# Expert-index hand-off moved from Pool to the Vector engine, and earlier release of the filter-window slot before the transforms

A Trainium2 kernel in raw Bass, reviewed for correctness before it was run.

## The reference

~~~python
import math
import jax, jax.numpy as jnp
from jax import lax
import numpy as np
D_MODEL = 1024
BATCH = 1
SEQ = 128
DEPTH = 2
DEC_BATCH = 1
DEC_SEQ = 512
PAST_LEN = 128
GRID_W = 64
CHUNK = 128
EPS = 1e-6
A_WIDTH = 256
A_GROUPS = 4
B_WIDTH = 256
CONV_W = 3
FILTER_EMB = 33
FILTER_HIDDEN = 64
FILTER_FAST_DECAY = 0.3
FILTER_SLOW_DECAY = 1.5
FILTER_TARGET = 1e-2
MLA_HEADS = 8
Q_RANK = 256
KV_RANK = 128
NOPE_DIM = 64
ROPE_DIM = 32
V_DIM = 64
ROPE_BASE = 10000.0
GATE_COLS = 3 * D_MODEL
A_COLS = 2 * A_WIDTH
B_COLS = 3 * B_WIDTH
C_COLS = Q_RANK + KV_RANK + ROPE_DIM
IN_COLS = GATE_COLS + A_COLS + B_COLS + C_COLS
PEER_HEADS = 8
N_KEYS = 128
N_EXPERTS = N_KEYS * N_KEYS
PEER_KEY_DIM = 256
PEER_TOPK = 16
PEER_BLOCK = 128
kernel_name = 'hybrid_gmlp_hyena_mla_peer_diffusion_step'
def rms_norm(x, g):
    xf = x.astype(jnp.float32)
    y = xf * lax.rsqrt(jnp.mean(xf * xf, axis=-1, keepdims=True) + EPS)
    return (y * g.astype(jnp.float32)).astype(x.dtype)
def axial_rope_tables(n_tokens, dtype):
    rows = n_tokens // GRID_W
    row = jnp.broadcast_to(jnp.arange(rows)[:, None], (rows, GRID_W)).reshape(-1)
    col = jnp.broadcast_to(jnp.arange(GRID_W)[None, :], (rows, GRID_W)).reshape(-1)
    quarter = ROPE_DIM // 4
    inv_freq = ROPE_BASE ** (-jnp.arange(quarter, dtype=jnp.float32) / quarter)
    ang = jnp.stack([row, col], axis=-1).astype(jnp.float32)[:, :, None] * inv_freq
    return jnp.cos(ang).astype(dtype), jnp.sin(ang).astype(dtype)
def apply_axial_rope(x, cos, sin):
    xr = x.reshape(x.shape[:-1] + (2, 2, ROPE_DIM // 4))
    x1, x2 = xr[..., 0, :], xr[..., 1, :]
    out = jnp.stack([x1 * cos - x2 * sin, x2 * cos + x1 * sin], axis=-2)
    return out.reshape(x.shape)
def chunk_gating_mlp(z, w_s, b_s):
    bsz, L, _ = z.shape
    z = jax.nn.gelu(z)
    u, v = jnp.split(z, 2, axis=-1)
    v = v.reshape(bsz, L // CHUNK, CHUNK, A_GROUPS, A_WIDTH // A_GROUPS)
    mixed = jnp.einsum('gpq,bnqgc->bnpgc', w_s, v) + b_s.T[:, :, None]
    return u * mixed.reshape(bsz, L, A_WIDTH)
def short_conv(z, w, b):
    L = z.shape[1]
    pad = CONV_W // 2
    zp = jnp.pad(z, ((0, 0), (pad, CONV_W - 1 - pad), (0, 0)))
    out = b
    for k in range(CONV_W):
        out = out + zp[:, k:k + L] * w[k]
    return out
def hyena_filter(L, w1, b1, w2, b2, w3):
    f32 = jnp.float32
    t = jnp.linspace(0.0, 1.0, L, dtype=f32)[:, None]
    bands = (FILTER_EMB - 1) // 2
    f = jnp.linspace(1e-4, bands - 1, bands, dtype=f32)
    w = 2.0 * math.pi * jnp.arange(L, dtype=f32)[:, None] / L
    z = jnp.concatenate([t, jnp.cos(f * w), -jnp.sin(f * w)], axis=-1)
    h = jnp.sin(z @ w1.astype(f32) + b1.astype(f32))
    h = jnp.sin(h @ w2.astype(f32) + b2.astype(f32))
    h = (h @ w3.astype(f32)).reshape(L, 2, B_WIDTH)
    deltas = jnp.abs(jnp.linspace(math.log(FILTER_TARGET) / FILTER_FAST_DECAY,
                                  math.log(FILTER_TARGET) / FILTER_SLOW_DECAY, B_WIDTH, dtype=f32))
    h = h * jnp.exp(-t * deltas)[:, None, :]
    fwd, bwd = h[:, 0], h[:, 1]
    return jnp.concatenate([fwd, jnp.zeros((1, B_WIDTH), f32), bwd[:0:-1]], axis=0)
def long_conv(u, h_circ, skip):
    L = u.shape[1]
    uf = u.astype(jnp.float32)
    U = jnp.fft.rfft(uf, n=2 * L, axis=1)
    Hf = jnp.fft.rfft(h_circ, n=2 * L, axis=0)
    y = jnp.fft.irfft(U * Hf[None], n=2 * L, axis=1)[:, :L]
    return (y + uf * skip.astype(jnp.float32)).astype(u.dtype)
def hyena_branch(z, conv_w, conv_b, w1, b1, w2, b2, w3, skip):
    z = short_conv(z, conv_w, conv_b)
    x0, x1, v = jnp.split(z, 3, axis=-1)
    h_circ = hyena_filter(z.shape[1], w1, b1, w2, b2, w3)
    return x0 * long_conv(x1 * v, h_circ, skip)
def latent_attention(q_lat, q_pe, ckv, kpe):
    bsz, Lq, H, _ = q_lat.shape
    nb = Lq // CHUNK
    scale = (NOPE_DIM + ROPE_DIM) ** -0.5
    def to_blocks(a):
        return jnp.moveaxis(a.reshape((bsz, nb, CHUNK) + a.shape[2:]), 1, 0)
    def block(args):
        ql, qp = args
        s = (jnp.einsum('bqhc,bkc->bhqk', ql, ckv) + jnp.einsum('bqhr,bkr->bhqk', qp, kpe)).astype(jnp.float32) * scale
        p = jax.nn.softmax(s, axis=-1).astype(ckv.dtype)
        return jnp.einsum('bhqk,bkc->bqhc', p, ckv)
    o = lax.map(block, (to_blocks(q_lat), to_blocks(q_pe)))
    return jnp.moveaxis(o, 0, 1).reshape(bsz, Lq, H, KV_RANK)
def peer_ffn(h, w_q, sub_keys, u_tab, v_tab):
    bsz, L, D = h.shape
    tok = h.reshape(-1, D)
    T = tok.shape[0]
    q = (tok @ w_q).reshape(T, PEER_HEADS, 2, PEER_KEY_DIM // 2)
    s = jnp.einsum('thsk,snk->thsn', q, sub_keys).astype(jnp.float32)
    sv, si = lax.top_k(s, PEER_TOPK)
    cand_s = (sv[..., 0, :, None] + sv[..., 1, None, :]).reshape(T, PEER_HEADS, PEER_TOPK * PEER_TOPK)
    cand_i = (si[..., 0, :, None] * N_KEYS + si[..., 1, None, :]).reshape(T, PEER_HEADS, PEER_TOPK * PEER_TOPK)
    top_s, top_pos = lax.top_k(cand_s, PEER_TOPK)
    idx = jnp.take_along_axis(cand_i, top_pos, axis=-1)
    g = jax.nn.softmax(top_s, axis=-1).astype(h.dtype)
    nb = T // PEER_BLOCK
    def block(args):
        tb, ib, gb = args
        a = jax.nn.gelu(jnp.einsum('tkd,td->tk', jnp.take(u_tab, ib, axis=0), tb))
        return jnp.einsum('tk,tkd->td', gb * a, jnp.take(v_tab, ib, axis=0))
    out = lax.map(block, (tok.reshape(nb, PEER_BLOCK, D),
                          idx.reshape(nb, PEER_BLOCK, PEER_HEADS * PEER_TOPK),
                          g.reshape(nb, PEER_BLOCK, PEER_HEADS * PEER_TOPK)))
    return out.reshape(bsz, L, D)
def trunk_layer(x, cond, lp, ctx_kv, rope):
    bsz, L, _ = x.shape
    mod = jax.nn.silu(cond) @ lp['w_ada'] + lp['b_ada']
    sh1, sc1, g1, sh2, sc2, g2 = jnp.split(mod[:, None, :], 6, axis=-1)
    h = rms_norm(x, lp['norm1']) * (1.0 + sc1) + sh1
    proj = h @ lp['w_in']
    c0 = GATE_COLS
    c1 = c0 + A_COLS
    c2 = c1 + B_COLS
    c3 = c2 + Q_RANK
    c4 = c3 + KV_RANK
    gates, za, zb, zq, zkv, kpe = jnp.split(proj, [c0, c1, c2, c3, c4], axis=-1)
    ya = chunk_gating_mlp(za, lp['a_ws'], lp['a_bs'])
    yb = hyena_branch(zb, lp['b_conv_w'], lp['b_conv_b'], lp['b_filt_w1'], lp['b_filt_b1'],
                      lp['b_filt_w2'], lp['b_filt_b2'], lp['b_filt_w3'], lp['b_skip'])
    q = (rms_norm(zq, lp['q_norm']) @ lp['w_uq']).reshape(bsz, L, MLA_HEADS, NOPE_DIM + ROPE_DIM)
    q_nope, q_pe = q[..., :NOPE_DIM], q[..., NOPE_DIM:]
    ckv = rms_norm(zkv, lp['kv_norm'])
    own_ckv, own_kpe = ckv, kpe
    if rope is not None:
        cos, sin = rope
        q_pe = apply_axial_rope(q_pe, cos[:, None], sin[:, None])
        kpe = apply_axial_rope(kpe, cos, sin)
    if ctx_kv is not None:
        ckv = jnp.concatenate([ckv, ctx_kv[0]], axis=1)
        kpe = jnp.concatenate([kpe, ctx_kv[1]], axis=1)
    q_lat = jnp.einsum('blhn,chn->blhc', q_nope, lp['w_uk'])
    o_lat = latent_attention(q_lat, q_pe, ckv, kpe)
    yc = jnp.einsum('blhc,chv->blhv', o_lat, lp['w_uv']).reshape(bsz, L, MLA_HEADS * V_DIM)
    ga, gb, gc = jnp.split(jax.nn.sigmoid(gates), 3, axis=-1)
    merged = ga * (ya @ lp['w_branch_a']) + gb * (yb @ lp['w_branch_b']) + gc * (yc @ lp['w_branch_c'])
    x = x + g1 * (merged @ lp['w_out'])
    h2 = rms_norm(x, lp['norm2']) * (1.0 + sc2) + sh2
    x = x + g2 * peer_ffn(h2, lp['peer_wq'], lp['peer_sub_keys'], lp['peer_u'], lp['peer_v'])
    return x, own_ckv, own_kpe
def setup_inputs(seed: int = 0) -> dict:
    key = jax.random.key(seed)
    ks = iter(jax.random.split(key, 48))
    D = D_MODEL
    def nrm(shape, scale):
        return jax.random.normal(next(ks), shape, jnp.float32) * scale
    return {
        'x_prompt': nrm((BATCH, SEQ, D), 1.0),
        'x_sample': nrm((DEC_BATCH, DEC_SEQ, D), 1.0),
        'cache_ckv': nrm((DEC_BATCH, DEPTH, PAST_LEN, KV_RANK), 1.0),
        'cache_kpe': nrm((DEC_BATCH, DEPTH, PAST_LEN, ROPE_DIM), 1.0),
        'c': nrm((DEC_BATCH, D), 1.0),
        'c_ctx': nrm((D,), 1.0),
        'w_ada': nrm((DEPTH, D, 6 * D), 0.5 * D ** -0.5),
        'b_ada': nrm((DEPTH, 6 * D), 0.02),
        'norm1': 1.0 + nrm((DEPTH, D), 0.02),
        'norm2': 1.0 + nrm((DEPTH, D), 0.02),
        'w_in': nrm((DEPTH, D, IN_COLS), D ** -0.5),
        'a_ws': nrm((DEPTH, A_GROUPS, CHUNK, CHUNK), CHUNK ** -0.5),
        'a_bs': 1.0 + nrm((DEPTH, A_GROUPS, CHUNK), 0.02),
        'b_conv_w': nrm((DEPTH, CONV_W, B_COLS), CONV_W ** -0.5),
        'b_conv_b': nrm((DEPTH, B_COLS), 0.02),
        'b_filt_w1': nrm((DEPTH, FILTER_EMB, FILTER_HIDDEN), FILTER_EMB ** -0.5),
        'b_filt_b1': nrm((DEPTH, FILTER_HIDDEN), 0.02),
        'b_filt_w2': nrm((DEPTH, FILTER_HIDDEN, FILTER_HIDDEN), FILTER_HIDDEN ** -0.5),
        'b_filt_b2': nrm((DEPTH, FILTER_HIDDEN), 0.02),
        'b_filt_w3': nrm((DEPTH, FILTER_HIDDEN, 2 * B_WIDTH), 0.05 * FILTER_HIDDEN ** -0.5),
        'b_skip': nrm((DEPTH, B_WIDTH), 0.1),
        'q_norm': 1.0 + nrm((DEPTH, Q_RANK), 0.02),
        'kv_norm': 1.0 + nrm((DEPTH, KV_RANK), 0.02),
        'w_uq': nrm((DEPTH, Q_RANK, MLA_HEADS * (NOPE_DIM + ROPE_DIM)), Q_RANK ** -0.5),
        'w_uk': nrm((DEPTH, KV_RANK, MLA_HEADS, NOPE_DIM), KV_RANK ** -0.5),
        'w_uv': nrm((DEPTH, KV_RANK, MLA_HEADS, V_DIM), KV_RANK ** -0.5),
        'w_branch_a': nrm((DEPTH, A_WIDTH, D), A_WIDTH ** -0.5),
        'w_branch_b': nrm((DEPTH, B_WIDTH, D), B_WIDTH ** -0.5),
        'w_branch_c': nrm((DEPTH, MLA_HEADS * V_DIM, D), (MLA_HEADS * V_DIM) ** -0.5),
        'w_out': nrm((DEPTH, D, D), D ** -0.5),
        'peer_wq': nrm((DEPTH, D, PEER_HEADS * PEER_KEY_DIM), D ** -0.5),
        'peer_sub_keys': nrm((DEPTH, 2, N_KEYS, PEER_KEY_DIM // 2), (PEER_KEY_DIM // 2) ** -0.5),
        'peer_u': nrm((DEPTH, N_EXPERTS, D), D ** -0.5),
        'peer_v': nrm((DEPTH, N_EXPERTS, D), PEER_HEADS ** -0.5),
        'final_norm': 1.0 + nrm((D,), 0.02),
    }
def reference(x_prompt, x_sample, cache_ckv, cache_kpe, c, c_ctx, w_ada, b_ada, norm1, norm2, w_in,
              a_ws, a_bs, b_conv_w, b_conv_b, b_filt_w1, b_filt_b1, b_filt_w2, b_filt_b2, b_filt_w3, b_skip,
              q_norm, kv_norm, w_uq, w_uk, w_uv, w_branch_a, w_branch_b, w_branch_c, w_out,
              peer_wq, peer_sub_keys, peer_u, peer_v, final_norm):
    rope = axial_rope_tables(x_sample.shape[1], x_sample.dtype)
    ctx_cond = c_ctx[None, :]
    xp, xs = x_prompt, x_sample
    new_ckv, new_kpe = [], []
    for l in range(DEPTH):
        lp = {
            'w_ada': w_ada[l], 'b_ada': b_ada[l], 'norm1': norm1[l], 'norm2': norm2[l], 'w_in': w_in[l],
            'a_ws': a_ws[l], 'a_bs': a_bs[l], 'b_conv_w': b_conv_w[l], 'b_conv_b': b_conv_b[l],
            'b_filt_w1': b_filt_w1[l], 'b_filt_b1': b_filt_b1[l], 'b_filt_w2': b_filt_w2[l],
            'b_filt_b2': b_filt_b2[l], 'b_filt_w3': b_filt_w3[l], 'b_skip': b_skip[l],
            'q_norm': q_norm[l], 'kv_norm': kv_norm[l], 'w_uq': w_uq[l], 'w_uk': w_uk[l], 'w_uv': w_uv[l],
            'w_branch_a': w_branch_a[l], 'w_branch_b': w_branch_b[l], 'w_branch_c': w_branch_c[l],
            'w_out': w_out[l], 'peer_wq': peer_wq[l], 'peer_sub_keys': peer_sub_keys[l],
            'peer_u': peer_u[l], 'peer_v': peer_v[l],
        }
        xp, ckv_l, kpe_l = trunk_layer(xp, ctx_cond, lp, None, None)
        new_ckv.append(ckv_l)
        new_kpe.append(kpe_l)
        xs, _, _ = trunk_layer(xs, c, lp, (cache_ckv[:, l], cache_kpe[:, l]), rope)
    y_prompt = rms_norm(xp, final_norm)
    y_sample = rms_norm(xs, final_norm)
    state_ckv = jnp.stack(new_ckv, axis=1)
    state_kpe = jnp.stack(new_kpe, axis=1)
    return (y_prompt, y_sample, state_ckv, state_kpe)
_drawn_inputs = setup_inputs
def setup_inputs(seed=0):
    import zlib
    import numpy as np
    out = dict(_drawn_inputs(seed))
    spreads = {}
    factors = {'cache_ckv': 6.235,
     'cache_kpe': 8.0,
     'norm1': 2.947,
     'norm2': 14.536,
     'a_bs': 8.0,
     'b_conv_b': 8.0,
     'b_filt_b1': 8.0,
     'b_filt_b2': 8.0,
     'q_norm': 8.0,
     'kv_norm': 8.954,
     'final_norm': 7.995}
    for name, (base, spread) in spreads.items():
        noise = np.random.default_rng([zlib.crc32(name.encode()), seed]).standard_normal(out[name].shape)
        drawn = base * np.exp(spread * noise) if base else spread * noise
        out[name] = __import__('jax').numpy.asarray(drawn.astype(out[name].dtype))
    for name, factor in factors.items():
        out[name] = (out[name] * factor).astype(out[name].dtype)
    return out
~~~

## The kernel before

This version passed the check below.

Parts that the change does not touch are left out, as marked.

~~~python
from contextlib import ExitStack
import concourse.bass as bass
from concourse import mybir
ALU = mybir.AluOpType
ACT = mybir.ActivationFunctionType
AX = mybir.AxisListType
F32 = mybir.dt.float32
U32 = mybir.dt.uint32
P = 128
D = 1024
KC = D // P
LAYERS = 2
SAMPLE, PROMPT, PAST = 512, 128, 128
T = SAMPLE + PROMPT
TILES = T // P
STILES = SAMPLE // P
EPS = 1e-6
A_W = B_W = 256
HEADS, NOPE, ROPE, VD = 8, 64, 32, 64
Q_RANK, KV_RANK = 256, 128
QH = NOPE + ROPE
SCALE = float(QH) ** -0.5
EMB, HID = 33, 64
PH, TOPK, NKEYS = 8, 16, 128
EXPERTS = PH * TOPK
COL_U = 3 * D
COL_V = COL_U + A_W
COL_B = COL_V + A_W
COL_Q = COL_B + 3 * B_W
COL_KV = COL_Q + Q_RANK
KV_COLS = KV_RANK + ROPE
SLOTS = 4
CW = 256
N_ADA = 6 * D // CW
CH_Q = N_ADA
CH_B = CH_Q + 4
CH_WIN = CH_B + 3
CH_DFT = CH_WIN + 1
CH_GATE = CH_DFT + 4
CH_OUT = CH_GATE + 4 * (D // CW)
CH_PQ = CH_OUT + D // CW
CHUNKS = CH_PQ + PH * 2 * P // CW
assert CHUNKS % SLOTS == 0 and CH_GATE % SLOTS == 0 and CH_PQ % SLOTS == 0
R_ADA, R_N1, R_N2, R_CW, R_CB, R_SK, R_QN, R_B1, R_B2 = 0, 48, 56, 64, 82, 88, 90, 92, 93
R_ALL = 94
C_ID, C_DFT, C_COS, C_SIN, C_PERM, C_WIN, C_Z = 0, 128, 640, 1152, 1664, 1792, 2304
C_IOTA = C_Z + T
C_Q = C_IOTA + 16
C_ALL = C_Q + T
ROWS_U, ROWS_V = 4, 4
LAST = EXPERTS - TOPK
H_TOK = 4
# ... lines 53 to 67 left out
PAIRS = HEADS * TILES
VALUES_LAG = TILES + 2
STEPS = PAIRS + VALUES_LAG + 2
# ... lines 71 to 83 left out
SIDE = side_table()
assert len(SIDE) == PAIRS + HEADS + HEADS // 2
TURN = turn_table()
TURNS = len(TURN)
FIRST_TURNS = TILES + 1
# ... lines 89 to 95 left out
def build(nc, x_prompt, x_sample, cache_ckv, cache_kpe, c, c_ctx, w_ada, b_ada, norm1, norm2, w_in,
# ... lines 97 to 100 left out
    with ExitStack() as ctx:
        def sb(name, shape, dt=F32):
            return ctx.enter_context(nc.sbuf_tensor(name, shape, dt))
        def sem(name):
            return ctx.enter_context(nc.semaphore(name))
# ... lines 106 to 143 left out
        ARENA = 2 * PH * T
# ... lines 145 to 209 left out
        ps = ctx.enter_context(nc.psum_tensor("ps", [P, 8 * 512], F32))
# ... lines 211 to 214 left out
        def acc(name):
            return accs[TURN[name] % 2]
        acc_full = [sem("acc_full0"), sem("acc_full1")]
        acc_free = [sem("acc_free0"), sem("acc_free1")]
# ... lines 219 to 223 left out
        PARAM_DMAS = 25
# ... lines 225 to 227 left out
        branch_in = signal("branch_in", 16 * 3 * (D // CW))
        w_free = signal("w_free", CHUNKS, SLOTS)
        par_ready = signal("par_ready", 1)
        turned_ready = signal("turned_ready", 1)
# ... lines 232 to 242 left out
        sin_ready = signal("sin_ready", 2)
        taps_ready = signal("taps_ready", 1)
        spec_ready = signal("spec_ready", TILES)
        yf_ready = signal("yf_ready", 1)
# ... lines 247 to 259 left out
        exp_ready = signal("exp_ready", PAIRS)
        prob_ready = signal("prob_ready", PAIRS)
        values_full = signal("values_full", HEADS)
        ol_ready = signal("ol_ready", HEADS)
        yc_ready = signal("yc_ready", HEADS // 2)
        sig_ready = signal("sig_ready", 3 * KC)
        merged_credit = signal("merged_credit", 3 * KC + 2)
        merged_ready = signal("merged_ready", 3 * KC)
        xmix_ready = signal("xmix_ready", KC)
        pq_ready = signal("pq_ready", 2 * PH)
        soft_in = signal("soft_in", TILES)
        soft_exp = signal("soft_exp", TILES)
        sel_ready = signal("sel_ready", TILES)
        idx_taken = signal("idx_taken", TILES)
        tok_ready = signal("tok_ready", TILES)
        stage_ready = signal("stage_ready", 3 * (TILES - 1))
        y_full = signal("y_full", TILES)
        rows_u_in = [signal(f"rows_u_in{s}", 16 * TILES * EXPERTS // ROWS_U) for s in range(ROWS_U)]
        rows_v_in = [signal(f"rows_v_in{s}", 16 * TILES * EXPERTS // ROWS_V) for s in range(ROWS_V)]
        rows_u_free = signal("rows_u_free", TILES * EXPERTS, ROWS_U)
        rows_v_free = signal("rows_v_free", TILES * EXPERTS, ROWS_V)
        dots_ready = signal("dots_ready", TILES * PH)
        acts_ready = signal("acts_ready", TILES * PH)
        diag_ready = signal("diag_ready", TILES * PH)
        ytok_ready = signal("ytok_ready", TILES)
        x_done = signal("x_done", TILES)
        fin_ready = sem("fin_ready")
        yrow_ready = sem("yrow_ready")
        y_out = sem("y_out")
        passed = {"pe": sem("passed_pe"), "dve": sem("passed_dve"), "pool": sem("passed_pool"),
                  "sp": sem("passed_sp")}
        def carry_waits(eng, name):
            eng.sem_inc(passed[name], 1)
        block = ctx.enter_context(nc.Block())
        @block.sync
        def _(sp):
# ... lines 296 to 298 left out
            sp.dma_start(cond_rows[2 * KC:, :], final_norm.rearrange("(k p) -> k p", p=P)).then_inc(x_in, 16)
            sp.dma_start(x_rows[:, 0:STILES, :], x_sample[0].rearrange("(j p) d -> p j d", p=P)).then_inc(x_in, 16)
            sp.dma_start(x_rows[:, STILES, :], x_prompt[0]).then_inc(x_in, 16)
            def load(l, n, src, more=0):
                slot = n % SLOTS
                k, cols = src.shape[1], src.shape[2]
                sp.wait_ge(w_free.sem, l * CHUNKS + n + more + 1)
                sp.dma_start(ring[:, slot, 0:k * cols].rearrange("p (k n) -> p k n", k=k), src)\
                    .then_inc(w_in_slot[slot].sem, 16)
            def cols_of(w, l, start, n=CW):
                return w[l, :, bass.ds(start, n)].rearrange("(k p) n -> p k n", p=P)
            with sp.Fori(0, LAYERS) as l:
                with sp.Fori(0, N_ADA // SLOTS) as i:
# ... lines 312 to 319 left out
                for s in range(5):
                    load(l, CH_WIN + s, tables[s].rearrange("p (j n) -> p j n", j=STILES))
                with sp.Fori(0, D // CW) as i:
                    for s in range(3):
                        load(l, CH_GATE + s, cols_of(w_in, l, s * D + i * CW), i * SLOTS)
                    sp.wait_ge(w_free.sem, l * CHUNKS + CH_GATE + 3 + i * SLOTS + 1)
                    stack = ring[:, 3, :].rearrange("p (k n) -> p k n", k=KC)
                    k0 = 0
# ... lines 328 to 336 left out
                sp.wait_ge(x_done.sem, x_done.after(l, TILES))
                carry_waits(sp, "sp")
            for j in range(TILES):
                sp.wait_ge(yrow_ready, j + 1)
# ... lines 341 to 344 left out
        def _(pe):
# ... lines 346 to 348 left out
            def close_turn(name, mm):
                mm.then_inc(acc_full[TURN[name] % 2], 1)
            def release(n):
                pe.drain().then_inc(w_free.sem, n)
            def chunk_arrived(l, n, more=0):
                slot, m = n % SLOTS, n // SLOTS + 1
                if slot == SLOTS - 1 and n >= CH_OUT:
                    m -= D // CW
                pe.wait_ge(w_in_slot[slot].sem, w_in_slot[slot].after(l, 16 * m) + 16 * more)
                return ring[:, slot, :].rearrange("p (k n) -> p k n", k=KC)
            def product(a, lhs, rhs, arriving=None):
                n = len(lhs)
                for lo, hi in ((0, SAMPLE), (SAMPLE, T)):
# ... lines 362 to 391 left out
            with pe.Fori(0, LAYERS) as l:
                pe.wait_ge(cond_ready, 2)
                carry_waits(pe, "pe")
                with pe.Fori(0, N_ADA // SLOTS) as i:
                    for s in range(SLOTS):
# ... lines 397 to 411 left out
                a = open_turn(l, "filt1")
                carry_waits(pe, "pe")
                mm = product(a[0:HID], [f_w1[:, :]], [cst[0:EMB, C_Z:C_Z + T]])
                close_turn("filt1", mm)
                a = open_turn(l, "mod")
                pe.wait_ge(adac_ready.sem, adac_ready.after(l, N_ADA))
                carry_waits(pe, "pe")
                for n in range(6 * KC):
                    mm = pe.transpose(a[:, 2 * n:2 * n + 2], mod_rows[0:2, n * P:(n + 1) * P], ident[0:2, 0:2])
# ... lines 421 to 423 left out
                pe.wait_ge(sin_ready.sem, sin_ready.after(l, 1))
                carry_waits(pe, "pe")
                mm = product(a[0:HID], [f_w2[:, :]], [hid[0:HID, 0, :]])
                close_turn("filt2", mm)
                wq, wkv, wv, wu = (chunk_arrived(l, CH_Q + s) for s in range(4))
                wkv = ring[:, 1, 0:KC * KV_COLS].rearrange("p (k n) -> p k n", k=KC)
                for j in range(TILES):
# ... lines 431 to 437 left out
                    close_turn(("token", j), mm)
                release(3)
                for c in range(2):
                    a = open_turn(l, ("u", c))
                    mm = product(a, blocks(wu, c * P), h_k)
                    close_turn(("u", c), mm)
                release(1)
                for c in range(6):
                    a = open_turn(l, ("conv", c))
                    w = chunk_arrived(l, CH_B + c // 2)
                    mm = product(a, blocks(w, c % 2 * P), h_k)
                    close_turn(("conv", c), mm)
                    if c % 2:
                        release(1)
                    if c == 1:
                        for name, tiles in (("filt3a", (0, 1, 2)), ("filt3b", (3, 4))):
                            a = open_turn(l, name)
                            pe.wait_ge(sin_ready.sem, sin_ready.after(l, 2))
                            for n, j in enumerate(tiles):
                                mm = pe.matmul(a[:, n * 512:(n + 1) * 512], hid[0:HID, 1, j * P:(j + 1) * P], f_w3[:, :],
                                               start=True, stop=True)
                            close_turn(name, mm)
                a = open_turn(l, "mix_a")
                pe.wait_ge(zc_ready.sem, zc_ready.after(l, TILES))
                pe.wait_ge(turned_ready.sem, turned_ready.after(l, 1))
                for c in range(2):
                    for j in range(TILES):
                        at = (c * TILES + j) * P
                        for g in (2 * c, 2 * c + 1):
                            out = a[(g % 2) * 64:(g % 2) * 64 + 64, at:at + P]
                            pe.matmul(out, v_tok[:, j, g * 64:(g + 1) * 64], turned[:, g, :], start=True, stop=False)
                            mm = pe.matmul(out, one_row[:, :], abs_row[:, g, :], start=False, stop=True)
                close_turn("mix_a", mm)
                a = open_turn(l, "hy_turn")
                pe.wait_ge(x1v_ready.sem, x1v_ready.after(l, 1))
                for j in range(TILES):
                    for c in range(2):
                        at = (j * 2 + c) * P
                        mm = pe.transpose(a[:, at:at + P], cv[:, 2 + c, j * P:(j + 1) * P], ident)
                close_turn("hy_turn", mm)
                pe.wait_ge(lat_ready.sem, lat_ready.after(l, 1))
                for name, tiles in (("at_turn0", (0, 1, 2)), ("at_turn1", (3, 4))):
                    a = open_turn(l, name)
                    for n, j in enumerate(tiles):
                        for b in range(4):
                            mm = pe.transpose(a[:, n * 512 + b * P:n * 512 + (b + 1) * P],
                                              zc[:, j, b * P:(b + 1) * P], ident)
                    close_turn(name, mm)
                pe.wait_ge(taps_ready.sem, taps_ready.after(l, 1))
                pe.wait_ge(hyu_ready.sem, hyu_ready.after(l, 1))
                carry_waits(pe, "pe")
                pe.drain().then_inc(w_free.sem, 1)
                cos, sin, icos, isin = (chunk_arrived(l, CH_DFT + s).rearrange("p k n -> p (k n)")
                                        .rearrange("p (j n) -> p j n", j=STILES) for s in range(4))
                for q in range(TILES):
                    a = open_turn(l, ("dft", q))
                    for at, lo, big, small in ((0, 0, cos, 0), (512, B_W, sin, 1)):
                        if q < STILES:
                            for j in range(STILES):
                                mm = pe.matmul(a[:, at:at + 512], big[:, j, q * P:(q + 1) * P], hy[:, j, lo:lo + 512],
                                               start=j == 0, stop=j == STILES - 1)
                        else:
                            w = cst[:, C_DFT + small * P:C_DFT + (small + 1) * P]
                            mm = pe.matmul(a[:, at:at + 512], w, hy[:, STILES, lo:lo + 512], start=True, stop=True)
                    close_turn(("dft", q), mm)
                    if q == STILES - 1:
                        release(2)
                pe.wait_ge(yf_ready.sem, yf_ready.after(l, 1))
                for c in range(2):
                    a = open_turn(l, ("idft", c))
                    for n, (m, at) in enumerate([(m, at) for m in range(STILES) for at in (0, B_W)]):
                        w = icos if at == 0 else isin
                        pe.matmul(a[:, 0:SAMPLE], y_f[:, m, at + c * P:at + (c + 1) * P], w[:, m, :],
                                  start=n == 0, stop=n == 2 * STILES - 1)
                    for n, at in enumerate((0, B_W)):
                        w = cst[:, C_DFT + (2 + n) * P:C_DFT + (3 + n) * P]
                        mm = pe.matmul(a[:, SAMPLE:T], y_f[:, STILES, at + c * P:at + (c + 1) * P], w,
                                       start=n == 0, stop=n == 1)
                    close_turn(("idft", c), mm)
                release(2)
                pe.wait_ge(lat_t_ready.sem, lat_t_ready.after(l, 1))
                a = open_turn(l, "rope")
# ... lines 520 to 534 left out
                def scores(m):
                    h, j = m // TILES, m % TILES
                    a = open_turn(l, ("S", m))
                    if j == 0:
                        pe.wait_ge(k_ready.sem, k_ready.after(l, h + 1))
                    keys = ((0, 0, SAMPLE), (SAMPLE, T, T + PAST)) if j < STILES else ((0, SAMPLE, T),)
                    for at, lo, hi in keys:
                        mm = pe.matmul(a[:, at:at + hi - lo], q_t[:, h, j * P:(j + 1) * P], k_h[h % 2][:, lo:hi],
                                       start=True, stop=True)
                    close_turn(("S", m), mm)
                def turn_probs(m):
                    open_side(("T", m))
                    pe.wait_ge(prob_ready.sem, prob_ready.after(l, m + 1))
                    for b in range(TILES if m % TILES < STILES else 1):
                        mm = pe.transpose(side[:, b * P:(b + 1) * P], prob[:, m % 3, b * P:(b + 1) * P], ident)
                    mm.then_inc(side_full.sem, 1)
                def values(m):
                    h, b = m // TILES, m % TILES
                    if b == 0:
                        pe.wait_ge(side_free.sem, side_free.after(l, SIDE[("T", h * TILES + TILES - 1)] + 1))
                        if h:
                            pe.wait_ge(ol_ready.sem, ol_ready.after(l, h))
                    w = zc[:, b, Q_RANK:Q_RANK + KV_RANK] if b < STILES else past[:, 0, :]
                    pe.matmul(values_at[0][2], w, prob_t[h % 2][:, b, :], start=b == 0, stop=b == TILES - 1)
                    if b == TILES - 1:
                        pe.matmul(values_at[1][2], zc[:, STILES, Q_RANK:Q_RANK + KV_RANK], prob_tp[h % 2],
                                  start=True, stop=True).then_inc(values_full.sem, 1)
                def head_out(i):
# ... lines 563 to 587 left out
                y_k = [[u_t[:, k, :] for k in range(2)], [cv[:, 2 + k, :] for k in range(2)],
                       yc_k]
                carry_waits(pe, "pe")
                with pe.Fori(0, D // CW) as i:
                    for b in range(3):
# ... lines 593 to 646 left out
                def staged(j, n):
                    pe.wait_ge(stage_ready.sem, stage_ready.after(l, n + 1) + j * 3)
                def peer_tile(j, out, more, following):
                    for h in range(PH):
                        if following and h < 2:
# ... lines 652 to 657 left out
                        for k in range(TOPK):
                            n = h * TOPK + k
                            s = n % ROWS_V
                            pe.wait_ge(rows_v_in[s].sem,
                                       rows_v_in[s].after(l, 16 * (n // ROWS_V + 1)) + j * (16 * EXPERTS // ROWS_V))
                            for half in range(2):
                                cols = slice(half * 512, (half + 1) * 512)
                                mm = pe.matmul(y_acc[:, cols], diag[h % 2][:, k, :], rows_v[:, s, cols],
                                               start=n == 0, stop=n == EXPERTS - 1)
                            mm.then_inc(rows_v_free.sem, 1)
                    pe.drain().then_inc(y_full.sem, 1)
                    a = open_turn(l, out, more)
# ... lines 670 to 691 left out
        def _(act):
# ... lines 693 to 723 left out
            with act.Fori(0, LAYERS) as l:
# ... lines 725 to 789 left out
                act.wait_ge(lat_ready.sem, lat_ready.after(l, 1))
                act.dma_start(state_ckv[0, l], zc[:, STILES, Q_RANK:Q_RANK + KV_RANK]).then_inc(state_out.sem, 16)
                act.dma_start(state_kpe[0, l], zc[:, STILES, 384:384 + ROPE]).then_inc(state_out.sem, 16)
                def take_keys(h):
                    act.wait_ge(side_full.sem, side_full.after(l, SIDE[("K", h)] + 1))
# ... lines 795 to 869 left out
                def queries(j, n):
                    return pq_t[:, n * PH:(n + 1) * PH, bass.ds(j * P, P)]
                def peer_tile(j, following):
                    for h in range(PH):
                        if following and h == 0:
# ... lines 875 to 910 left out
        def _(dve):
# ... lines 912 to 931 left out
            with dve.Fori(0, LAYERS) as l:
# ... lines 933 to 994 left out
                for c in range(6):
# ... lines 996 to 1009 left out
                    if c == 1:
# ... lines 1011 to 1020 left out
                        dve.tensor_tensor(hy[:, :, 2 * B_W:], y_f[:, :, 0:B_W], y_f[:, :, B_W:], ALU.subtract)
                        dve.drain().then_inc(taps_ready.sem, 1)
                dve.tensor_tensor(cv[:, 2:4, :], cv[:, 2:4, :], cv[:, 4:6, :], ALU.mult).then_inc(x1v_ready.sem, 1)
                a = full(l, "mix_a")
# ... lines 1025 to 1110 left out
                def best_keys(name, more, n, g0, g1):
                    a = full(l, name, more)
                    carry_waits(dve, "dve")
                    heads = [(g, (n * PH + g) // 2, g % 2) for g in range(g0, g1)]
                    src = [a[:, g * P:(g + 1) * P] for g in range(PH)]
# ... lines 1116 to 1130 left out
                def pair_sums():
                    dve.tensor_copy(top_f, top_i)
                    for h in range(PH):
                        dve.tensor_tensor(cand[:, h * 256:(h + 1) * 256].rearrange("p (a b) -> p a b", a=TOPK),
                                          top_v[:, h, 0, :, None].to_broadcast([P, TOPK, TOPK]),
                                          top_v[:, h, 1, None, :].to_broadcast([P, TOPK, TOPK]), ALU.add)
                    dve.drain()
                def max_sums(at):
# ... lines 1139 to 1151 left out
                def positions():
                    dve.tensor_tensor(best_e, best_v, best_v[:, :, 0:1].to_broadcast([P, PH, TOPK]), ALU.subtract)\
                        .then_inc(soft_in.sem, 1)
                    dve.tensor_scalar(best_a[:, 0, :], best_p, 4, None, ALU.logical_shift_right)
                    dve.tensor_scalar(best_a[:, 1, :], best_p, 15, None, ALU.bitwise_and)
                    dve.drain()
                    dve.tensor_copy(best_f, best_a)
                    dve.drain()
                def match_places(side):
                    dve.tensor_tensor(cand.rearrange("p (n k) -> p n k", k=TOPK),
                                      best_f[:, side, :, None].to_broadcast([P, EXPERTS, TOPK]),
                                      cst[:, None, C_IOTA:C_IOTA + TOPK].to_broadcast([P, EXPERTS, TOPK]),
                                      ALU.is_equal)
                    dve.drain()
                def pick_keys(side):
                    hit = cand.rearrange("p (h n k) -> p h n k", h=PH, k=TOPK)
                    dve.tensor_tensor(hit, hit, top_f[:, :, side, None, :].to_broadcast([P, PH, TOPK, TOPK]),
                                      ALU.mult)
                    dve.drain()
                def sum_keys(side):
                    dve.tensor_reduce(best_i[:, side, :], cand.rearrange("p (n k) -> p n k", k=TOPK), AX.X, ALU.add)
                    dve.drain()
                def indices(j):
                    dve.scalar_tensor_tensor(best_i[:, 0, :], best_i[:, 0, :], float(NKEYS), best_i[:, 1, :],
                                             ALU.mult, ALU.add)
                    dve.drain()
                    dve.tensor_scalar(idx_next, best_i[:, 0, :], table_base[:, :], None, ALU.add)\
                        .then_inc(sel_ready.sem, 1)
                def gates(j):
                    dve.wait_ge(soft_exp.sem, soft_exp.after(l, 1) + j)
                    dve.tensor_reduce(best_s, best_e, AX.X, ALU.add)
                    dve.drain()
                    dve.reciprocal(best_r, best_s)
                    dve.drain()
                    dve.tensor_tensor(g_next.rearrange("p (h k) -> p h k", h=PH),
                                      best_e, best_r[:, :, None].to_broadcast([P, PH, TOPK]), ALU.mult)
                def select_part(j, h, quarter):
                    at = (h, quarter)
                    if h in (1, 2):
                        best_keys(("next_key", h - 1), j * 2, h - 1, 2 * quarter, 2 * quarter + 2)
# ... lines 1192 to 1199 left out
                    elif at == (4, 0):
                        max_sums(8)
                    elif at == (4, 1):
                        place_sums(8)
                        positions()
                    elif at == (5, 0) or at == (5, 3):
                        match_places(quarter // 3)
                    elif at == (5, 1) or at == (6, 0):
                        pick_keys(h - 5)
                    elif at == (5, 2) or at == (6, 1):
                        sum_keys(h - 5)
                    elif at == (6, 2):
                        dve.wait_ge(idx_taken.sem, idx_taken.after(l, 1) + j)
                        indices(j + 1)
                    elif at == (6, 3):
                        gates(j + 1)
                def add_output(j, out, more):
                    a = full(l, out, more)
                    for k in range(KC):
                        at = x_t[:, k, bass.ds(j * P, P)]
                        dve.scalar_tensor_tensor(at, a[:, k * P:(k + 1) * P], g2_cur[:, k:k + 1], at,
                                                 ALU.mult, ALU.add)
                    give_back(out)
                    dve.drain().then_inc(x_done.sem, 1)
                def diagonals(j, h):
                    if h >= 2:
                        dve.wait_ge(rows_v_free.sem, rows_v_free.after(l, (h - 1) * TOPK) + j * EXPERTS)
                    dve.wait_ge(acts_ready.sem, acts_ready.after(l, h + 1) + j * PH)
                    for k in range(TOPK):
                        n = h * TOPK + k
                        ins = dve.tensor_scalar(diag[h % 2][:, k, :], ident, acts[:, n:n + 1],
                                                g_cur[:, n:n + 1], ALU.mult, ALU.mult)
                    ins.then_inc(diag_ready.sem, 1)
                def dot_products(j, h, k0, k1):
                    for k in range(k0, k1):
                        n = h * TOPK + k
                        s = n % ROWS_U
                        dve.wait_ge(rows_u_in[s].sem,
                                    rows_u_in[s].after(l, 16 * (n // ROWS_U + 1)) + j * (16 * EXPERTS // ROWS_U))
                        dve.tensor_tensor_reduce(rows_u[:, s, :], rows_u[:, s, :], tok_cur, 1.0, 0.0, ALU.mult,
                                                 ALU.add, dots[:, n:n + 1]).then_inc(rows_u_free.sem, 1)
                def peer_tile(j, previous, following):
                    dve.drain()
                    dve.tensor_copy(g_cur[:, :], g_next)
                    dve.wait_ge(tok_ready.sem, tok_ready.after(l, 1) + j)
                    for h in range(PH):
                        if h:
                            diagonals(j, h - 1)
                        for quarter in range(4):
                            if following:
                                select_part(j, h, quarter)
                            dot_products(j, h, quarter * TOPK // 4, (quarter + 1) * TOPK // 4)
                        dve.drain().then_inc(dots_ready.sem, 1)
                        if previous is not None and h == 0:
                            add_output(previous, "peer_out", previous * 2)
                        if h == 0:
                            dve.tensor_copy(g2_cur[:, :], g2_all[:].rearrange("p j k -> p (j k)")[:, bass.ds(j * KC, KC)])
                            dve.drain()
                    diagonals(j, PH - 1)
                for n in range(2):
                    best_keys(("key", n), 0, n, 0, PH)
                pair_sums()
                max_sums(0)
                place_sums(0)
                drop_best()
                max_sums(8)
                place_sums(8)
                positions()
                for which in range(2):
                    match_places(which)
                    pick_keys(which)
                    sum_keys(which)
                indices(0)
                gates(0)
                dve.drain()
                with dve.Fori(0, 1) as j:
                    peer_tile(j, None, True)
                with dve.Fori(0, TILES - 2) as j:
                    peer_tile(j + 1, j, True)
                with dve.Fori(TILES - 2, TILES - 1) as j:
                    peer_tile(j + 1, j, False)
                add_output(TILES - 1, "peer_last", 0)
                dve.tensor_scalar(table_base[:, :], table_base[:, :], float(NKEYS * NKEYS), None, ALU.add)
            dve.wait_ge(root_ready.sem, root_ready.after(LAYERS, 1))
            dve.reciprocal(rinv[:, :], root[:, :])
            dve.drain()
# ... lines 1286 to 1290 left out
        def _(pool):
            pool.memset(par_rows[:, :], 0.0).then_inc(par_zero, 1)
            pool.memset(mean_w[:, :], 1.0 / D).then_inc(setup_done, 1)
            pool.memset(one_row[:, :], 1.0).then_inc(setup_done, 1)
            pool.memset(eps_t[:, :], EPS).then_inc(setup_done, 1)
            pool.memset(table_base[:, :], 0.0).then_inc(setup_done, 1)
            pool.sem_inc(rows_u_free.sem, ROWS_U)
            pool.sem_inc(rows_v_free.sem, ROWS_V)
            def gather(rows, idx, free, came, table, l, j, n, slots):
                s = n % slots
                pool.wait_ge(free.sem, free.after(l, n + 1 - slots) + j * EXPERTS)
                carry_waits(pool, "pool")
                pool.indirect_dma_start(rows[:, s, :], None, table, bass.IndirectOffsetOnAxis(
                    ap=idx, axis=0)).then_inc(came[s].sem, 16)
            u_rows, v_rows = (w.rearrange("l n d -> (l n) d") for w in (peer_u, peer_v))
            with pool.Fori(0, LAYERS) as l:
                def take_indices(j):
                    pool.wait_ge(sel_ready.sem, sel_ready.after(l, 1) + j)
                    carry_waits(pool, "pool")
                    pool.tensor_copy(idx_u, idx_next)
                    pool.drain().then_inc(idx_taken.sem, 1)
                def u_row(j, n):
                    gather(rows_u, idx_u[:, n:n + 1], rows_u_free, rows_u_in, u_rows, l, j, n, ROWS_U)
                def v_row(j, n):
                    idx, at = (idx_u, n) if n < LAST else (idx_last, n - LAST)
                    gather(rows_v, idx[:, at:at + 1], rows_v_free, rows_v_in, v_rows, l, j, n, ROWS_V)
                def later_heads(j):
                    for n in range(TOPK, EXPERTS):
                        u_row(j, n)
                        v_row(j, n - TOPK)
                        if n == 4 * TOPK:
                            pool.wait_ge(rows_v_free.sem, rows_v_free.after(l, 0) + j * EXPERTS)
                            carry_waits(pool, "pool")
                            pool.tensor_copy(idx_last, idx_u[:, LAST:])
                            pool.drain()
                    for n in range(LAST, LAST + ROWS_V):
                        v_row(j, n)
                    for s in range(ROWS_U):
                        pool.wait_ge(rows_u_in[s].sem, rows_u_in[s].after(l, 16 * EXPERTS // ROWS_U)
                                     + j * (16 * EXPERTS // ROWS_U))
                    for s in range(ROWS_V):
                        pool.wait_ge(rows_v_in[s].sem, rows_v_in[s].after(l, 16 * LAST // ROWS_V)
                                     + j * (16 * EXPERTS // ROWS_V))
                    carry_waits(pool, "pool")
                with pool.Fori(0, 1) as j:
                    take_indices(j)
                    for n in range(TOPK):
                        u_row(j, n)
                    later_heads(j)
                with pool.Fori(0, TILES - 1) as j:
                    take_indices(j + 1)
                    for n in range(TOPK):
                        u_row(j + 1, n)
                        if n < TOPK - ROWS_V:
                            v_row(j, LAST + ROWS_V + n)
                    later_heads(j + 1)
                with pool.Fori(TILES - 1, TILES) as j:
                    for n in range(LAST + ROWS_V, EXPERTS):
                        v_row(j, n)
_INS = ['x_prompt', 'x_sample', 'cache_ckv', 'cache_kpe', 'c', 'c_ctx', 'w_ada', 'b_ada', 'norm1', 'norm2', 'w_in',
        'a_ws', 'a_bs', 'b_conv_w', 'b_conv_b', 'b_filt_w1', 'b_filt_b1', 'b_filt_w2', 'b_filt_b2', 'b_filt_w3',
        'b_skip', 'q_norm', 'kv_norm', 'w_uq', 'w_uk', 'w_uv', 'w_branch_a', 'w_branch_b', 'w_branch_c', 'w_out',
        'peer_wq', 'peer_sub_keys', 'peer_u', 'peer_v', 'final_norm']
_OUTS = [((1, PROMPT, D), 'float32'), ((1, SAMPLE, D), 'float32'), ((1, LAYERS, PROMPT, KV_RANK), 'float32'),
         ((1, LAYERS, PROMPT, ROPE), 'float32')]
def shape_constants():
    import math
    import numpy as np
    f32 = np.float32
    def transform(length):
        theta = math.pi * np.outer(np.arange(length), np.arange(length) + 0.5) / length
        return np.cos(theta), np.sin(theta), np.cos(theta).T / length, np.sin(theta).T / length
    def positions(length):
        t = np.linspace(0.0, 1.0, length, dtype=f32)[:, None]
        bands = (EMB - 1) // 2
        f = np.linspace(1e-4, bands - 1, bands, dtype=f32)
        w = (f32(2.0 * math.pi) * np.arange(length, dtype=f32)[:, None] / f32(length)).astype(f32)
        z = np.concatenate([t, np.cos(f * w), -np.sin(f * w)], axis=-1)
        deltas = np.abs(np.linspace(math.log(1e-2) / 0.3, math.log(1e-2) / 1.5, B_W, dtype=f32))
        fwd = np.exp(-t * deltas)
        bwd = fwd.copy()
        bwd[0] = 0.0
        return z.T, np.concatenate([fwd, bwd], axis=1)
    def by_partition(m):
        return m.reshape(STILES, P, -1).transpose(1, 0, 2).reshape(P, -1)
    cst = np.zeros((P, C_ALL), f32)
    cst[:, C_ID:C_ID + P] = np.eye(P)
    cst[:, C_DFT:C_DFT + 4 * P] = np.concatenate(transform(PROMPT), axis=1)
    tok = np.arange(SAMPLE)
    quarter = ROPE // 4
    inv = (f32(10000.0) ** (-np.arange(quarter, dtype=f32) / quarter)).astype(f32)
    for r in range(P):
        axis, half, f = r % ROPE // (2 * quarter), r % (2 * quarter) // quarter, r % quarter
        ang = (tok // 64 if axis == 0 else tok % 64).astype(f32) * inv[f]
        cst[r, C_COS:C_COS + SAMPLE] = np.cos(ang)
        cst[r, C_SIN:C_SIN + SAMPLE] = np.sin(ang)
        other = r + quarter if half == 0 else r - quarter
        cst[other, C_PERM + r] = -1.0 if half == 0 else 1.0
        if r < NOPE:
            cst[r, C_Q:C_Q + T] = SCALE
        elif r < QH:
            cst[r, C_Q:C_Q + SAMPLE] = SCALE * np.cos(ang)
            cst[r, C_Q + SAMPLE:C_Q + T] = SCALE
        else:
            cst[r, C_Q:C_Q + SAMPLE] = SCALE * np.sin(ang) * (-1.0 if half == 0 else 1.0)
    z_s, win_s = positions(SAMPLE)
    z_p, win_p = positions(PROMPT)
# ... lines 1398 to 1403 left out
def kernel(**inputs):
# ... lines 1405 to 1411 left out
    for name, a in [(n, inputs[n]) for n in _INS] + [("consts", cst), ("tables", tables)]:
        a = _np.ascontiguousarray(a)
        arrays[f"in_{name}_dram"] = a
        args.append(nc.dram_tensor(f"in_{name}_dram", a.shape, _mybir.dt.from_np(a.dtype), kind="ExternalInput").ap())
    for i, (shape, dtype) in enumerate(_OUTS):
        dt = _mybir.dt.from_np(_np.dtype(dtype))
        args.append(nc.dram_tensor(f"out_{i}_dram", shape, dt, kind="ExternalOutput").ap())
# ... lines 1419 to 1422 left out
~~~

## The change

The Pool engine should only issue gathers, so the copies into `idx_u` and `idx_last` move to the Vector engine, which already waits for most of the rows that read them. `idx_ready` and `last_ready` replace `sel_ready` and `idx_taken`, and Pool no longer waits at the end of each tile for its own row DMAs. On the Tensor engine, the window's ring slot is released as soon as the taps are made, so the last transform table loads earlier. The forward transform then waits only for `cos` and `sin`, and the inverse waits for `icos` and `isin`.

~~~diff
--- before.py
+++ after.py
@@ -268,10 +268,10 @@
         xmix_ready = signal("xmix_ready", KC)
         pq_ready = signal("pq_ready", 2 * PH)
         soft_in = signal("soft_in", TILES)
         soft_exp = signal("soft_exp", TILES)
-        sel_ready = signal("sel_ready", TILES)
-        idx_taken = signal("idx_taken", TILES)
+        idx_ready = signal("idx_ready", TILES)
+        last_ready = signal("last_ready", TILES)
         tok_ready = signal("tok_ready", TILES)
         stage_ready = signal("stage_ready", 3 * (TILES - 1))
         y_full = signal("y_full", TILES)
         rows_u_in = [signal(f"rows_u_in{s}", 16 * TILES * EXPERTS // ROWS_U) for s in range(ROWS_U)]
@@ -456,8 +456,11 @@
                             for n, j in enumerate(tiles):
                                 mm = pe.matmul(a[:, n * 512:(n + 1) * 512], hid[0:HID, 1, j * P:(j + 1) * P], f_w3[:, :],
                                                start=True, stop=True)
                             close_turn(name, mm)
+                pe.wait_ge(taps_ready.sem, taps_ready.after(l, 1))
+                carry_waits(pe, "pe")
+                release(1)
                 a = open_turn(l, "mix_a")
                 pe.wait_ge(zc_ready.sem, zc_ready.after(l, TILES))
                 pe.wait_ge(turned_ready.sem, turned_ready.after(l, 1))
                 for c in range(2):
@@ -482,14 +485,13 @@
                         for b in range(4):
                             mm = pe.transpose(a[:, n * 512 + b * P:n * 512 + (b + 1) * P],
                                               zc[:, j, b * P:(b + 1) * P], ident)
                     close_turn(name, mm)
-                pe.wait_ge(taps_ready.sem, taps_ready.after(l, 1))
                 pe.wait_ge(hyu_ready.sem, hyu_ready.after(l, 1))
-                carry_waits(pe, "pe")
-                pe.drain().then_inc(w_free.sem, 1)
-                cos, sin, icos, isin = (chunk_arrived(l, CH_DFT + s).rearrange("p k n -> p (k n)")
-                                        .rearrange("p (j n) -> p j n", j=STILES) for s in range(4))
+                def transform(s):
+                    return chunk_arrived(l, CH_DFT + s).rearrange("p k n -> p (k n)")\
+                        .rearrange("p (j n) -> p j n", j=STILES)
+                cos, sin = transform(0), transform(1)
                 for q in range(TILES):
                     a = open_turn(l, ("dft", q))
                     for at, lo, big, small in ((0, 0, cos, 0), (512, B_W, sin, 1)):
                         if q < STILES:
@@ -501,8 +503,9 @@
                             mm = pe.matmul(a[:, at:at + 512], w, hy[:, STILES, lo:lo + 512], start=True, stop=True)
                     close_turn(("dft", q), mm)
                     if q == STILES - 1:
                         release(2)
+                icos, isin = transform(2), transform(3)
                 pe.wait_ge(yf_ready.sem, yf_ready.after(l, 1))
                 for c in range(2):
                     a = open_turn(l, ("idft", c))
                     for n, (m, at) in enumerate([(m, at) for m in range(STILES) for at in (0, B_W)]):
@@ -1174,10 +1177,14 @@
                 def indices(j):
                     dve.scalar_tensor_tensor(best_i[:, 0, :], best_i[:, 0, :], float(NKEYS), best_i[:, 1, :],
                                              ALU.mult, ALU.add)
                     dve.drain()
-                    dve.tensor_scalar(idx_next, best_i[:, 0, :], table_base[:, :], None, ALU.add)\
-                        .then_inc(sel_ready.sem, 1)
+                    dve.tensor_scalar(idx_next, best_i[:, 0, :], table_base[:, :], None, ALU.add)
+                    dve.drain()
+                def pass_indices():
+                    dve.tensor_copy(idx_u, idx_next).then_inc(idx_ready.sem, 1)
+                def pass_last():
+                    dve.tensor_copy(idx_last, idx_u[:, LAST:]).then_inc(last_ready.sem, 1)
                 def gates(j):
                     dve.wait_ge(soft_exp.sem, soft_exp.after(l, 1) + j)
                     dve.tensor_reduce(best_s, best_e, AX.X, ALU.add)
                     dve.drain()
@@ -1208,9 +1215,8 @@
                         pick_keys(h - 5)
                     elif at == (5, 2) or at == (6, 1):
                         sum_keys(h - 5)
                     elif at == (6, 2):
-                        dve.wait_ge(idx_taken.sem, idx_taken.after(l, 1) + j)
                         indices(j + 1)
                     elif at == (6, 3):
                         gates(j + 1)
                 def add_output(j, out, more):
@@ -1254,8 +1260,16 @@
                             add_output(previous, "peer_out", previous * 2)
                         if h == 0:
                             dve.tensor_copy(g2_cur[:, :], g2_all[:].rearrange("p j k -> p (j k)")[:, bass.ds(j * KC, KC)])
                             dve.drain()
+                        if h == 3:
+                            pass_last()
+                    if following:
+                        for s in range(ROWS_V):
+                            dve.wait_ge(rows_v_in[s].sem, rows_v_in[s].after(l, 16 * LAST // ROWS_V)
+                                        + j * (16 * EXPERTS // ROWS_V))
+                        carry_waits(dve, "dve")
+                        pass_indices()
                     diagonals(j, PH - 1)
                 for n in range(2):
                     best_keys(("key", n), 0, n, 0, PH)
                 pair_sums()
@@ -1269,8 +1283,9 @@
                     match_places(which)
                     pick_keys(which)
                     sum_keys(which)
                 indices(0)
+                pass_indices()
                 gates(0)
                 dve.drain()
                 with dve.Fori(0, 1) as j:
                     peer_tile(j, None, True)
@@ -1303,13 +1318,8 @@
                 pool.indirect_dma_start(rows[:, s, :], None, table, bass.IndirectOffsetOnAxis(
                     ap=idx, axis=0)).then_inc(came[s].sem, 16)
             u_rows, v_rows = (w.rearrange("l n d -> (l n) d") for w in (peer_u, peer_v))
             with pool.Fori(0, LAYERS) as l:
-                def take_indices(j):
-                    pool.wait_ge(sel_ready.sem, sel_ready.after(l, 1) + j)
-                    carry_waits(pool, "pool")
-                    pool.tensor_copy(idx_u, idx_next)
-                    pool.drain().then_inc(idx_taken.sem, 1)
                 def u_row(j, n):
                     gather(rows_u, idx_u[:, n:n + 1], rows_u_free, rows_u_in, u_rows, l, j, n, ROWS_U)
                 def v_row(j, n):
                     idx, at = (idx_u, n) if n < LAST else (idx_last, n - LAST)
@@ -1317,29 +1327,18 @@
                 def later_heads(j):
                     for n in range(TOPK, EXPERTS):
                         u_row(j, n)
                         v_row(j, n - TOPK)
-                        if n == 4 * TOPK:
-                            pool.wait_ge(rows_v_free.sem, rows_v_free.after(l, 0) + j * EXPERTS)
-                            carry_waits(pool, "pool")
-                            pool.tensor_copy(idx_last, idx_u[:, LAST:])
-                            pool.drain()
+                    pool.wait_ge(last_ready.sem, last_ready.after(l, 1) + j)
                     for n in range(LAST, LAST + ROWS_V):
                         v_row(j, n)
-                    for s in range(ROWS_U):
-                        pool.wait_ge(rows_u_in[s].sem, rows_u_in[s].after(l, 16 * EXPERTS // ROWS_U)
-                                     + j * (16 * EXPERTS // ROWS_U))
-                    for s in range(ROWS_V):
-                        pool.wait_ge(rows_v_in[s].sem, rows_v_in[s].after(l, 16 * LAST // ROWS_V)
-                                     + j * (16 * EXPERTS // ROWS_V))
-                    carry_waits(pool, "pool")
                 with pool.Fori(0, 1) as j:
-                    take_indices(j)
+                    pool.wait_ge(idx_ready.sem, idx_ready.after(l, 1) + j)
                     for n in range(TOPK):
                         u_row(j, n)
                     later_heads(j)
                 with pool.Fori(0, TILES - 1) as j:
-                    take_indices(j + 1)
+                    pool.wait_ge(idx_ready.sem, idx_ready.after(l, 2) + j)
                     for n in range(TOPK):
                         u_row(j + 1, n)
                         if n < TOPK - ROWS_V:
                             v_row(j, LAST + ROWS_V + n)
~~~

## The check

The check is the build for the chip, then a run in the instruction-level simulator with its race detector on. The run must end, and the outputs must be finite and agree with the reference within bounds. The ways it can end:

A. it passes
B. a data race: two accesses to the same memory (SBUF, PSUM or DRAM) that nothing orders, a PSUM bank conflict among them
C. a semaphore race: a wait that different increments can meet, or an increment or clear that is not ordered with a wait and can change what the wait sees
D. deadlock or hang: instructions wait on each other for ever, whether the build finds the cycle, the simulator stops, or the run times out
E. NaN or inf turns up in an output or on the way
F. wrong values: finite, but they differ from the reference by more than the check allows
G. a read of memory that was never written or still holds another tile's data, or an access out of bounds
H. the build refuses the kernel: no space, an operand or instruction that the hardware rules do not allow, or a check of the builder such as low-precision accumulation
I. the chip stops the program with an error

## The review, before the run

**`idx_u`: overwritten while gathers may still read it.** The only writer is now `pass_indices` on the Vector engine. The readers are Pool's gathers of u rows 0–127 and v rows 0–111.
- `dot_products` has waited on `rows_u_in[s]` for every u row before the copy.
- For v rows, the new loop waits for `16 * LAST // ROWS_V` = 448 per slot, plus 512 per tile. That is 28 DMAs per slot, exactly rows 0–111.
- Row 112 is the 29th DMA in slot 0. Its gather needs 109 rows freed, so row 108 has already landed. Its increments cannot stand in for the 28th DMA's.
- The last tile has no such wait. `add_output(TILES - 1, "peer_last", 0)` follows the Tensor engine's use of every v row, so the next layer's first `pass_indices` is ordered.

**`idx_last`: the place deserving least trust, because `pass_last` has no wait of its own.** Rows 112–127 of tile j-1 read it, and twelve of those gathers are issued during tile j.
- At h = 3, `diagonals(j, 2)` runs first and waits on `rows_v_free.after(l, 16) + j * EXPERTS`.
- The Tensor engine frees rows in order, each after waiting on `rows_v_in`. Sixteen frees in tile j therefore prove that all of tile j-1's rows landed.
- This is stricter than the old Pool wait, `after(l, 0)`.
- `pass_last` reads `idx_u` for tile j. `pass_indices` replaces it only after h = 7, with drains between.

**Same-engine hazards.** The Trainium skill's VectorE page warns that the implicit pipeline flush does not make a read-after-write safe. `indices` now ends with an explicit `dve.drain()`, and `peer_tile` opens with one before any read of `idx_u`. `idx_next` is now both written and read on the Vector engine, with explicit drains between each write and read and before the next overwrite, so dropping `idx_taken` is sound.

**Counts per layer.** `idx_ready` gets one increment before the loops, then one each from tiles 0–3: five. Pool waits for 1, then 2 through 5. `last_ready` gets five, and Pool waits for 1 through 5. Neither can run a tile ahead, since the next increment needs rows Pool has yet to issue.

**Deadlock.**
- The Vector engine waits for v row 111 before `diagonals(j, 7)`. That gather needs 108 rows freed, which uses diagonals only through h = 6, already issued at h = 7.
- Row 111 also follows u row 127, which needs 124 dots, already done.
- Pool's wait on `last_ready` needs only h = 3.
- Rows 112–115 need at most 112 freed rows, all covered by h ≤ 6. No cycle.

**Ring slots.**
- `CH_WIN` is 31 (slot 3); the four tables are 32–35 (slots 0–3).
- The release for 31 still follows those for 28–30, so `w_free` stays in chunk order.
- The Vector engine drains before `taps_ready`; the Tensor engine waits, carries and drains before releasing. The load of `isin` cannot overwrite a window still being read.
- Taps finish at c = 1 and need only `filt3a`, `filt3b` and the window. The earlier wait closes no loop.
- `release(2)` at q = 3 frees 32 and 33 only. Chunk 38 needs `w_free` at 39 (35 chunks released), so `icos` survives until its own release.
- q = 4 reads only `cst`.

**Lost carry after `hyu_ready`.** Matmuls follow it through more waits. `yf_ready` and `lat_ready` already work this way. The wait on `taps_ready` that protects the slot release stays, with its carry.

**Pool.** Each new wait precedes a `gather`, which carries waits before its DMA. Slot reuse remains guarded by `rows_u_free` and `rows_v_free`.

**Numerics and build.** Indices stay below 32768, exact in fp32. Copy shapes match the old ones, two semaphores replace two, and the visible code holds no stale use of the removed names.

Chances: A 87%, B 5%, C 1%, D 2%, E 0.5%, F 1.5%, G 0.5%, H 2%, I 0.5%.

Forecast: A.

## The result

The version passed the check.

## Why

**What the pass decides.** The check ran the version to its end with the race detector on, and the outputs agreed. No run with a guard left out is shown, so each slip below is reasoned from the code and not run.

**`idx_u` against gathers that still read it.** The readers are u rows 0–127 and v rows 0–111.
- For u rows, `dot_products` has waited on `rows_u_in[s]` for all 128 before the copy.
- For v rows, the new loop waits for `rows_v_in[s].after(l, 16 * LAST // ROWS_V)`. `LAST` is 112, so that is 28 DMAs per slot, or 448.
- A partly landed 28th DMA cannot be hidden by increments of the 29th. Row 112 is not issued until 109 rows are freed, and the Tensor engine frees row 108 only after waiting for it.

Had the v-row wait been left out, the copy could have replaced indices under a v gather. The dots prove that the u rows landed and, since Pool issues u row 127 after v row 110, whose gather needs 107 freed rows, that v rows 0–106 did; nothing there covers v row 111, which Pool issues after u row 127.

**`idx_last` without a wait of its own.** `pass_last()` sits at `if h == 3:`. In that trip `diagonals(j, h - 1)` is `diagonals(j, 2)`, which waits on `rows_v_free.after(l, (h - 1) * TOPK) + j * EXPERTS`, that is, 16 rows freed in the current tile. The Tensor engine frees rows in order, so every row of the tile before has landed, rows 112–127 included. In tiles after the first there is an earlier order too: at h = 0, `add_output(previous, "peer_out", previous * 2)` waits for a turn that the Tensor engine opens after using every v row of the tile before. `diagonals` itself waits on `rows_v_free` only `if h >= 2`. As far as the printed code shows, a copy at the start of the tile, ahead of all these waits, could have met the twelve gathers of the old rows 116–127 that Pool issues among the new tile's first sixteen u rows.

**Write and read on one engine.** `indices` now ends in `dve.drain()`, so `pass_indices` reads a finished `idx_next`. `peer_tile` opens with a drain, so `pass_last` reads a finished `idx_u`.

**Counts.** `idx_ready` rises once before the loops and once in each of the four tiles with `following` true: five per layer. Pool waits for 1, then 2 to 5. `last_ready` rises once per tile and Pool waits once per tile.

**Progress.** In the Vector engine's code, the v-row wait comes after the h = 7 dots and before `diagonals(j, PH - 1)`. In Pool's code, v row 111 comes last in the loop of `later_heads`, before the wait on `last_ready`. Row 111 needs 108 freed rows, which reach only into h = 6, and those diagonals were made at the start of h = 7. A wait that also took in row 115 would need 112 freed rows, still h = 6; but row 116 is issued only after the next `idx_ready`, so waiting for it there would have been a cycle.

**Ring slots.** The window is chunk 31 in slot 3, and `isin` is chunk 35 in the same slot. `release(1)` follows `taps_ready`, which follows a Vector drain, and it comes after the releases of chunks 28–30. Since `w_free` counts in chunk order, moving this release ahead of those would have let the wrong slot be refilled.

**Not settled.** Part of the taps code and the definition of `signal` are not printed. The dropped carry after `hyu_ready` was harmless in this run. The printed code does not show what the detector needs a carry for.

## On a chip

The Trainium skill's page "DMA: Bandwidth & Descriptors" says only the full count of 16 shows that a DMA has landed, and that increments of two DMAs sharing a semaphore can mix; the code keeps one semaphore per row slot and orders reuse of a slot, but nothing shown runs it on a chip. Whether the shorter waits save time there is also open: no timing is shown.

## The review in hindsight

The forecast was right. The step that decided it was looking for the guard of `pass_last` in another function: "At h = 3, `diagonals(j, 2)` runs first and waits on `rows_v_free.after(l, 16) + j * EXPERTS`", which replaces a Pool wait that the diff removes. The second was showing that row 112 cannot fill the count meant for the 28th DMA.

One phrase is too broad. "q = 4 reads only `cst`" holds for the weights, but the matmul there also reads `hy[:, STILES, lo:lo + 512]`. The conclusion stands, because no ring slot is read and `release(2)` at q = 3 frees only slots 0 and 1.

The dropped carry after `hyu_ready` was closed by likeness to other waits rather than by a derivation; the pass, not that argument, settles it.

## What to carry to other kernels

When a copy moves to another engine, list every reader of its destination, gathers in flight included, and find on the new engine the wait that proves each one finished; it may stand in a helper called earlier in the same trip. Put numbers on the wait and check that a later DMA on the same semaphore cannot supply its increments. Then check that what the new wait needs from its own engine, directly or through other engines, was issued before it in code order, and that same-engine reads of a fresh result are separated by an explicit drain or wait.
